# A change to a kernel

A Trainium2 kernel in raw Bass. Each change is traced through the code before it is run; then its result is given, and at the end why.

## The inputs

From the reference program:

~~~python
D_MODEL = 1024
BATCH = 1
SEQ = 1024
DEPTH = 1
MEM_LEN = 256
SB_HEADS = 8
SB_HEAD_DIM = D_MODEL // 16
SB_WIDTH = SB_HEADS * SB_HEAD_DIM
SB_BLOCK = 128
RET_HEADS = 4
RET_QK_DIM = D_MODEL // 8
RET_V_DIM = 2 * RET_QK_DIM
RET_QK_WIDTH = RET_HEADS * RET_QK_DIM
RET_V_WIDTH = RET_HEADS * RET_V_DIM
RET_CHUNK = 128
ROPE_BASE = 10000.0
N_BRANCHES = 2
OFF_SB_Q = 0
OFF_SB_K = OFF_SB_Q + SB_WIDTH
OFF_SB_V = OFF_SB_K + SB_WIDTH
OFF_RET_Q = OFF_SB_V + SB_WIDTH
OFF_RET_K = OFF_RET_Q + RET_QK_WIDTH
OFF_RET_V = OFF_RET_K + RET_QK_WIDTH
OFF_RET_G = OFF_RET_V + RET_V_WIDTH
OFF_GATE = OFF_RET_G + RET_V_WIDTH
IN_WIDTH = OFF_GATE + N_BRANCHES * D_MODEL
MEM_HEADS = 4
MEM_HEAD_DIM = D_MODEL // MEM_HEADS
FFN_HIDDEN = -(-8 * D_MODEL // (3 * 256)) * 256
DN_ALPHA = (2.0 * DEPTH) ** 0.25
DN_BETA = (8.0 * DEPTH) ** -0.25
LN_EPS = 1e-5
kernel_name = "hybrid_stickbreak_retention_deepnorm"
_drawn_inputs = setup_inputs
def setup_inputs(seed: int = 0) -> dict:
    key = jax.random.key(seed)
    ks = jax.random.split(key, 24)
    nrm = lambda k, shape: jax.random.normal(k, shape, jnp.float32)
    def dense(k, fan_in, fan_out, scale=1.0):
        return nrm(k, (DEPTH, fan_in, fan_out)) * (fan_in ** -0.5) * scale
    gain = lambda k: 1.0 + 0.02 * nrm(k, (DEPTH, D_MODEL))
    bias = lambda k, n: 0.02 * nrm(k, (DEPTH, n))
    col_scale = jnp.concatenate([
        jnp.ones((OFF_SB_V,), jnp.float32),
        jnp.full((SB_WIDTH,), DN_BETA, jnp.float32),
        jnp.ones((2 * RET_QK_WIDTH,), jnp.float32),
        jnp.full((RET_V_WIDTH,), DN_BETA, jnp.float32),
        jnp.ones((RET_V_WIDTH + N_BRANCHES * D_MODEL,), jnp.float32)])
    mem_kv_scale = jnp.concatenate([jnp.ones((D_MODEL,), jnp.float32),
                                    jnp.full((D_MODEL,), DN_BETA, jnp.float32)])
    return {
        "x": nrm(ks[0], (BATCH, SEQ, D_MODEL)),
        "mem": nrm(ks[1], (BATCH, MEM_LEN, D_MODEL)),
        "w_in": dense(ks[2], D_MODEL, IN_WIDTH) * col_scale,
        "b_gate": bias(ks[3], N_BRANCHES * D_MODEL),
        "w_sb_o": dense(ks[4], SB_WIDTH, D_MODEL),
        "w_ret_o": dense(ks[5], RET_V_WIDTH, D_MODEL),
        "w_mix_o": dense(ks[6], D_MODEL, D_MODEL, DN_BETA),
        "ln1_g": gain(ks[7]),
        "ln1_b": bias(ks[8], D_MODEL),
        "w_mem_q": dense(ks[9], D_MODEL, D_MODEL),
        "w_mem_kv": dense(ks[10], D_MODEL, 2 * D_MODEL) * mem_kv_scale,
        "w_mem_o": dense(ks[11], D_MODEL, D_MODEL, DN_BETA),
        "ln2_g": gain(ks[12]),
        "ln2_b": bias(ks[13], D_MODEL),
        "w_ffn_in": dense(ks[14], D_MODEL, 2 * FFN_HIDDEN, DN_BETA),
        "w_ffn_out": dense(ks[15], FFN_HIDDEN, D_MODEL, DN_BETA),
        "ln3_g": gain(ks[16]),
        "ln3_b": bias(ks[17], D_MODEL),
    }
def setup_inputs(seed=0):
    import zlib
    import numpy as np
    out = dict(_drawn_inputs(seed))
    spreads = {}
    factors = {'b_gate': 38.346,
     'ln1_g': 7.769,
     'ln1_b': 8.092,
     'ln2_g': 7.929,
     'ln2_b': 7.542,
     'ln3_g': 8.162,
     'ln3_b': 8.212}
    for name, (base, spread) in spreads.items():
        noise = np.random.default_rng([zlib.crc32(name.encode()), seed]).standard_normal(out[name].shape)
        drawn = base * np.exp(spread * noise) if base else spread * noise
        out[name] = __import__('jax').numpy.asarray(drawn.astype(out[name].dtype))
    for name, factor in factors.items():
        out[name] = (out[name] * factor).astype(out[name].dtype)
    return out
~~~

## The kernel

This version passes the check below. Parts that the changes do not touch are left out, as marked.

~~~python
from contextlib import ExitStack
import numpy as np
import concourse.bass as bass
from concourse import mybir
ALU = mybir.AluOpType
ACT = mybir.ActivationFunctionType
F32 = mybir.dt.float32
F32R = mybir.dt.float32r
AX_X = mybir.AxisListType.X
P = 128
D = 1024
SEQ = 1024
HALF = 512
# ... lines 14 to 18 left out
RET_HEADS, RET_QK, RET_V = 4, 128, 256
# ... lines 20 to 26 left out
QT = SEQ // P
# ... lines 28 to 34 left out
def f32(ap):
    return ap.bitcast(F32)
def half(hf):
    return slice(hf * HALF, (hf + 1) * HALF)
def layer_program(nc, xT, memT, stream8, stream7, params, rope, consts, outT):
    ctx = ExitStack()
    with ctx:
        def sem(name):
            return ctx.enter_context(nc.semaphore(name))
# ... lines 44 to 56 left out
        with ExitStack() as st:
            rq_hi, rq_lo = sb(st, "rq_hi", [P, SEQ], F32R), sb(st, "rq_lo", [P, SEQ], F32R)
            rk_hi, rk_lo = sb(st, "rk_hi", [P, SEQ], F32R), sb(st, "rk_lo", [P, SEQ], F32R)
            rv_hi, rv_lo = sb(st, "rv_hi", [P, QT, RET_V], F32R), sb(st, "rv_lo", [P, QT, RET_V], F32R)
            tmp_a, tmp_b = sb(st, "tmp_a", [P, SEQ]), sb(st, "tmp_b", [P, SEQ])
            rope_sb = sb(st, "rope_sb", [P, 2, SEQ])
            rp_hi, rp_lo = sb(st, "rp_hi", [P, 2, HALF], F32R), sb(st, "rp_lo", [P, 2, HALF], F32R)
            ro_hi, ro_lo = sb(st, "ro_hi", [P, 2, HALF], F32R), sb(st, "ro_lo", [P, 2, HALF], F32R)
            rs_hi, rs_lo = sb(st, "rs_hi", [P, 2, HALF], F32R), sb(st, "rs_lo", [P, 2, HALF], F32R)
            r_mean2, r_rstd = sb(st, "r_mean2", [P, HALF]), sb(st, "r_rstd", [P, HALF])
            silu_g = sb(st, "silu_g", [P, 2, SEQ])
# ... lines 68 to 97 left out
                hidden = sb(s2, "hidden", [P, SEQ])
        with ExitStack() as st:
            y_out = sb(st, "y_out", [P, KT, SEQ])
        with ExitStack() as st:
            mem_raw = sb(st, "mem_raw", [P, KT, MEM])
            mem_hi, mem_lo = sb(st, "mem_hi", [P, KT, MEM], F32R), sb(st, "mem_lo", [P, KT, MEM], F32R)
            mk_hi, mk_lo = sb(st, "mk_hi", [P, 2, MEM], F32R), sb(st, "mk_lo", [P, 2, MEM], F32R)
            mv_T = sb(st, "mv_T", [P, 2, MEM])
            mv_hi, mv_lo = sb(st, "mv_hi", [P, 2, MEM_DIM], F32R), sb(st, "mv_lo", [P, 2, MEM_DIM], F32R)
            with ExitStack() as s2:
                ln_mean2, ln_rstd = sb(s2, "ln_mean2", [P, SEQ]), sb(s2, "ln_rstd", [P, SEQ])
                ln_t = sb(s2, "ln_t", [P, 4, HALF])
                ln_x = sb(s2, "ln_x", [P, 4, HALF])
            with ExitStack() as s2:
                mq_hi, mq_lo = sb(s2, "mq_hi", [P, 2, SEQ], F32R), sb(s2, "mq_lo", [P, 2, SEQ], F32R)
                prob = [sb(s2, f"prob{hf}", [P, 4, MEM]) for hf in range(2)]
                pT_hi = [sb(s2, f"pT_hi{hf}", [P, 2, HALF], F32R) for hf in range(2)]
                pT_lo = [sb(s2, f"pT_lo{hf}", [P, 2, HALF], F32R) for hf in range(2)]
                neg_max, row_sum, inv_sum = ([sb(s2, f"{n}{hf}", [P, 4]) for hf in range(2)]
                                             for n in ("neg_max", "row_sum", "inv_sum"))
        unit = ctx.enter_context(nc.psum_tensor("unit", [P, 2, SEQ], F32))
        aux = ctx.enter_context(nc.psum_tensor("aux", [P, 4, HALF], F32))
        w_loaded = [sem(f"w_loaded{s}") for s in range(2)]
        w_hi_done, w_split, chunk_started = sem("w_hi_done"), sem("w_split"), sem("chunk_started")
        one_ready = sem("one_ready")
        consts_loaded, consts_ready = sem("consts_loaded"), sem("consts_ready")
        x_loaded = [sem(f"x_loaded{j}") for j in range(4)]
        x_hi_done, x_split = sem("x_hi_done"), sem("x_split")
        unit_ready = sem("unit_ready")
        unit_drained = [sem(f"unit_drained{s}") for s in range(2)]
        rope_loaded, rope_products, rotated, rot_hi, rot_split = (
            sem(n) for n in ("rope_loaded", "rope_products", "rotated", "rot_hi", "rot_split"))
# ... lines 130 to 137 stand in the diff
        ret_hi_done, ret_split = sem("ret_hi_done"), sem("ret_split")
        stick_consts, neg_loaded = sem("stick_consts"), sem("neg_loaded")
        gate_half_ready, gate_half_made = sem("gate_half_ready"), sem("gate_half_made")
        sqkv_hi, stick_scanned, w_ready, wt_ready, wt_hi, wt_split, sbo_ready, sbo_stored = (
            sem(n) for n in ("sqkv_hi", "stick_scanned", "w_ready", "wt_ready", "wt_hi", "wt_split",
                             "sbo_ready", "sbo_stored"))
        sbo_hi_done, sbo_split, branch_summed = sem("sbo_hi_done"), sem("sbo_split"), sem("branch_summed")
        mem_loaded, mem_hi_done, mem_split = sem("mem_loaded"), sem("mem_hi_done"), sem("mem_split")
        mkq_hi, s_ready, max_ready, neg_ready, exp_done, inv_ready, prob_ready = (
            sem(n) for n in ("mkq_hi", "s_ready", "max_ready", "neg_ready", "exp_done", "inv_ready", "prob_ready"))
        turn_ready, turn_hi, turn_split = sem("turn_ready"), sem("turn_hi"), sem("turn_split")
        silu_read, hid_hi, hid_lo = sem("silu_read"), sem("hid_hi"), sem("hid_lo")
        scaled_odd, y_ready, out_stored = sem("scaled_odd"), sem("y_ready"), sem("out_stored")
        class Norm:
            def __init__(self, tag):
                (self.a_hi, self.a_split, self.summed, self.first_half, self.added, self.last_summed, self.stat_hi,
                 self.stat_sq, self.sqr_hi, self.stat_split, self.sums_taken, self.mean_sq, self.var, self.std,
                 self.rstd, self.centered, self.scaled, self.affine, self.hi, self.done) = (
                    sem(f"{tag}_{n}") for n in (
                        "a_hi", "a_split", "summed", "first_half", "added", "last_summed", "stat_hi", "stat_sq",
                        "sqr_hi", "stat_split", "sums_taken", "mean_sq", "var", "std", "rstd", "centered", "scaled",
                        "affine", "hi", "done"))
        n1, n2, n3 = Norm("n1"), Norm("n2"), Norm("n3")
        block = ctx.enter_context(nc.Block())
        @block.sync
        def _(sp):
            sp.dma_start(ident[:], consts[0]).then_inc(consts_loaded, 16)
            sp.dma_start(causal[:], consts[1]).then_inc(consts_loaded, 16)
            sp.dma_start(par[:], params).then_inc(consts_loaded, 16)
            def stream(source, first, chunk, count, width):
                with sp.Fori(0, count // 2) as i:
                    for s in range(2):
# ... lines 170 to 185 left out
        def _(pool):
            def split(chunk, count, width):
                with pool.Fori(0, count // 2) as i:
                    for s in range(2):
# ... lines 190 to 195 left out
                        pool.tensor_tensor(w_lo[s][:, 0:width], w_raw[:, s, 0:width], f32(w_hi[s][:, 0:width]),
                                           ALU.subtract).then_inc(w_split, 1)
            pool.memset(one[:], 1.0).then_inc(one_ready, 1)
            pool.wait_ge(one_ready, 1)
            for s in range(2):
# ... lines 201 to 204 left out
                pool.tensor_tensor(w_lo[s][:], w_raw[:, s, :], f32(w_hi[s][:]), ALU.subtract).then_inc(w_split, 1)
            def single(c):
# ... lines 207 to 212 left out
                pool.tensor_tensor(w_lo[s][:], w_raw[:, s, :], f32(w_hi[s][:]), ALU.subtract).then_inc(w_split, 1)
            def normed_lo(m, qs):
                for q in qs:
                    hf, k = divmod(q, KT)
                    pool.wait_ge(m.hi, q + 1)
                    pool.tensor_tensor(x_lo[:, k, half(hf)], ln_x[:, q % 4, :], f32(x_hi[:, k, half(hf)]), ALU.subtract
# ... lines 219 to 238 left out
        def _(pe):
# ... lines 240 to 248 left out
                last = None
                for k in range(kts):
                    if arrived:
                        pe.wait_ge(arrived, before + k + 1)
                    if mid and k == kts // 2:
                        mid()
                    wk = slice((w0 + k) * P, (w0 + k + 1) * P)
                    for j, (out, cols) in enumerate(outs):
                        first = k == 0
                        x = pe.matmul(out, w_hi[s][:, wk], lo[:, k, cols], start=first, stop=False,
                                      skip_group_check=True)
                        if k == 0 and j == 0 and w0 == 0 and begins:
                            x.then_inc(chunk_started, 1)
                        pe.matmul(out, w_hi[s][:, wk], hi[:, k, cols], start=False, stop=False,
                                  skip_group_check=True)
                        last = pe.matmul(out, w_lo[s][:, wk], hi[:, k, cols], start=False, stop=(k == kts - 1),
                                         skip_group_check=True)
                return last
            def halves(u):
                return [(u[:, h * HALF:(h + 1) * HALF], slice(h * HALF, (h + 1) * HALF)) for h in range(2)]
            with pe.Fori(0, RET_HEADS) as h:
                def proj(k, c, arrived=None):
                    u = free_unit(U_RET, RU, h, k)
                    project(h * 6 + c, c % 2, halves(u), x_hi, x_lo, arrived=arrived).then_inc(unit_ready, 1)
                def turn_v(k, source):
                    u = free_unit(U_RET, RU, h, k)
                    for b in range(QT):
                        t = pe.transpose(u[:, b * P:(b + 1) * P], source[:, b * P:(b + 1) * P], ident[:])
                    t.then_inc(unit_ready, 1)
                pe.wait_ge(consts_ready, 2)
                proj(0, 0, x_split)
                proj(1, 1)
                proj(2, 2)
# ... lines 282 to 290 stand in the diff
                    triple(z, rk_hi[:, kb * P:(kb + 1) * P], rk_lo[:, kb * P:(kb + 1) * P],
                           rq_hi[:, q0:q0 + n], rq_lo[:, q0:q0 + n], True, True).then_inc(rz_ready, 1)
                def values(t):
                    hf, kb, q0, n = ret_tile(t)
                    u = unit[:, (7 + hf) % 2, :]
                    if kb == 0:
                        free_unit(U_RET, RU, h, 7 + hf)
                    pe.wait_ge(rp_split, h * 12 + (t + 1))
                    last_kb = 3 if hf == 0 else 7
                    for e in range(2):
                        c0 = e * HALF + q0 - hf * HALF
                        x = triple(u[:, c0:c0 + n], rv_hi[:, kb, e * P:(e + 1) * P], rv_lo[:, kb, e * P:(e + 1) * P],
                                   rp_hi[:, t % 2, 0:n], rp_lo[:, t % 2, 0:n], kb == 0, kb == last_kb)
                    if kb == last_kb:
                        x.then_inc(unit_ready, 1)
                def norm_sums(hf):
                    pe.wait_ge(rs_split, h * 2 + (hf + 1))
                    pe.wait_ge(ret_centered, h * 2 + hf)
                    for b, (hi, lo) in enumerate(((ro_hi, ro_lo), (rs_hi, rs_lo))):
                        for e in range(2):
                            pe.matmul(aux[:, 2 + b, :], ret_ones[:], lo[:, e, :], start=(e == 0), stop=False,
                                      skip_group_check=True)
# ... lines 313 to 326 stand in the diff
                u = free_unit(U_GRET, 2, n, 0)
                project(n * 2 + CH_GRET, 0, halves(u), x_hi, x_lo).then_inc(unit_ready, 1)
                u = free_unit(U_GRET, 2, n, 1)
                project(n * 2 + (CH_GRET + 1), 1, halves(u), ret_hi, ret_lo, arrived=ret_split).then_inc(unit_ready, 1)
            pe.wait_ge(stick_consts, 4)
            with pe.Fori(0, SB_PAIRS // 2) as i:
                for pp in range(2):
                    def sbu(k):
                        return free_unit(U_SB + SU * pp, 2 * SU, i, k)
                    def drained(k):
                        pe.wait_ge(unit_drained[k % 2], i * SU + (U_SB + SU * pp) // 2 + (k // 2 + 1))
                    def count(per_pair, k):
                        return i * (2 * per_pair) + (per_pair * pp + k)
                    for k in range(3):
                        c = 4 * pp + k
                        u = sbu(k)
                        project(i * 8 + (CH_SB + c), c % 2, halves(u), x_hi, x_lo).then_inc(unit_ready, 1)
                    drained(1)
                    u = sbu(3)
                    for b in range(QT):
                        t = pe.transpose(u[:, b * P:(b + 1) * P], sv_T[:, b * P:(b + 1) * P], ident[:])
                    t.then_inc(unit_ready, 1)
                    drained(0)
                    drained(2)
                    def logits(s):
                        qt, hd, n = stick_step(s)
                        q, rows = slice(qt * P, (qt + 1) * P), slice(hd * SB_DIM, (hd + 1) * SB_DIM)
                        u = sbu(4 + s)
                        for c0 in range(0, n, HALF):
                            c1 = min(n, c0 + HALF)
                            triple(u[:, c0:c1], sq_hi[rows, q], sq_lo[rows, q], sk_hi[rows, c0:c1], sk_lo[rows, c0:c1],
                                   True, False)
                        pe.matmul(u[:, n - P:n], ident_r[:], neg_r[:], start=False, stop=True,
# ... lines 360 to 544 left out
                    as_normed(n2, chunk, first, begins=False)
                with pe.Fori(0 if part else 1, kts) as j:
                    for g in range(2):
                        u = free_unit(first, 2, j, g)
                        project(j * 2 + (chunk + g), g, halves(u), x_hi, x_lo).then_inc(unit_ready, 1)
                chunk, first, tiles = chunk + 2 * kts, first + 2 * kts, tiles + kts
                pe.wait_ge(hid_lo, tiles)
                residual(n3, chunk, first, kts, None, part == 2)
                chunk, first = chunk + 8, first + 8
        @block.scalar
        def _(act):
            for j in range(4):
                act.dma_start(acc[:, 2 * j:2 * j + 2, :],
                              xT[2 * j * P:(2 * j + 2) * P, :].rearrange("(a p) t -> p a t", p=P)
                              ).then_inc(x_loaded[j], 16)
            for k in range(KT):
                act.wait_ge(x_loaded[k // 2], 16)
                act.activation(x_hi[:, k, :], acc[:, k, :], ACT.Copy).then_inc(x_hi_done, 1)
            with act.Fori(0, RET_HEADS) as h:
                def ready(k):
                    act.wait_ge(unit_ready, h * RU + (U_RET + k + 1))
                for w in range(2):
                    act.wait_ge(rotated, h * 2 + w)
                    act.dma_start(rope_sb[:].rearrange("p a t -> p (a t)"),
                                  rope[bass.ds(h * 2 + w, 1)].rearrange("a p t -> p (a t)")).then_inc(rope_loaded, 16)
                    act.wait_ge(rotated, h * 2 + (w + 1))
                    act.activation((rq_hi, rk_hi)[w][:], tmp_a[:], ACT.Copy).then_inc(rot_hi, 1)
                ready(2)
                act.wait_ge(rot_split, h * 2 + 2)
                act.activation(tmp_a[:], unit[:, 0, :], ACT.Copy).then_inc(unit_drained[0], 1)
                ready(3)
                act.activation(tmp_b[:], unit[:, 1, :], ACT.Copy).then_inc(unit_drained[1], 1)
                ready(4)
# ... lines 578 to 603 stand in the diff
                        diags += 1
                        if n > a:
                            act.wait_ge(diag_masked, h * 8 + diags)
# ... lines 607 to 619 stand in the diff
            with act.Fori(0, KT) as n:
                act.wait_ge(unit_ready, n * 2 + (U_GRET + 1))
                act.wait_ge(unit_drained[1], n + U_GRET // 2)
                act.activation(gate_ret[:], unit[:, 0, :], ACT.Sigmoid, bias=par[:, bass.ds(n + 56, 1)]
                               ).then_inc(unit_drained[0], 1)
            act.wait_ge(unit_drained[1], U_SB // 2)
            act.dma_start(neg[:], consts[2]).then_inc(neg_loaded, 16)
            with act.Fori(0, SB_PAIRS // 2) as i:
                for pp in range(2):
                    def ready(k):
                        act.wait_ge(unit_ready, i * (2 * SU) + (U_SB + SU * pp + k + 1))
                    def count(per_pair, k):
                        return i * (2 * per_pair) + (per_pair * pp + k)
                    ready(0)
                    act.activation(sq_hi[:], unit[:, 0, :], ACT.Copy, scale=SB_DIM ** -0.5).then_inc(sqkv_hi, 1)
                    ready(1)
                    act.activation(sv_T, unit[:, 1, :], ACT.Copy).then_inc(unit_drained[1], 1)
                    ready(2)
                    act.activation(sk_hi[:], unit[:, 0, :], ACT.Copy).then_inc(sqkv_hi, 1)
                    ready(3)
                    act.activation(sv_hi[:].rearrange("p b d -> p (b d)"), unit[:, 1, :], ACT.Copy).then_inc(sqkv_hi, 1)
                    def split_w(s):
                        qt, hd, n = stick_step(s)
                        act.wait_ge(wt_ready, count(16, s + 1))
                        act.activation(wT_hi[:, s % 2, 0:n], aux[:, 0:2, :].rearrange("p b t -> p (b t)")[:, 0:n],
                                       ACT.Copy).then_inc(wt_hi, 1)
                    def store(s):
                        qt, hd, n = stick_step(s)
                        two = qt // 2
                        act.wait_ge(sbo_ready, count(4, two + 1))
                        for hd in range(2):
                            act.activation(sb_out[hd * SB_DIM:(hd + 1) * SB_DIM, bass.ds(i * 2 + pp, 1),
                                                  two * 2 * P:(two + 1) * 2 * P].rearrange("p a t -> p (a t)"),
                                           aux[0:SB_DIM, 2, hd * 2 * P:(hd + 1) * 2 * P], ACT.Copy
                                           ).then_inc(sbo_stored, 1)
                    for s in range(19):
                        if 2 <= s <= 17:
                            split_w(s - 2)
                        if s < 16:
                            qt, hd, n = stick_step(s)
                            slot = s % 2
                            ready(4 + s)
                            act.activation(beta[:, s % 2, 0:n], unit[:, slot, 0:n], ACT.Sigmoid)
                            act.wait_ge(w_ready, count(16, s))
                            act.activation(stick[:, SEQ - n:SEQ], unit[:, slot, 0:n], ACT.Sigmoid, scale=-1.0
# ... lines 665 to 673 left out
            for k in range(4):
                act.wait_ge(sbo_stored, 8 * SB_PAIRS)
                act.activation(sbo_hi[:, k, :], sb_out[:, k, :], ACT.Copy).then_inc(sbo_hi_done, 1)
# ... lines 677 to 682 left out
            def split_a(m, before, value):
                for k in range(KT):
                    act.wait_ge(before, value(k))
                    act.activation(a_hi[:, k, :], acc[:, k, :], ACT.Copy).then_inc(m.a_hi, 1)
            def statistics(m, first, by_drain, between=None):
                def half_block(i, j, hf):
# ... lines 689 to 691 left out
                    act.activation(st_hi[hf][:], r, ACT.Copy).then_inc(m.stat_hi, 1)
                    act.activation(sqr[hf][:], r, ACT.Square).then_inc(m.stat_sq, 1)
# ... lines 694 to 700 left out
                def mean_square(hf):
                    act.wait_ge(m.sums_taken, 2 * KT - 1 + hf)
                    act.activation(ln_mean2[:, half(hf)], aux[:, hf, :], ACT.Square).then_inc(m.mean_sq, 1)
                def root(hf):
                    act.wait_ge(m.var, hf + 1)
                    act.activation(ln_mean2[:, half(hf)], ln_rstd[:, half(hf)], ACT.Sqrt).then_inc(m.std, 1)
# ... lines 707 to 714 left out
                mean_square(0)
# ... lines 716 to 720 left out
                root(0)
                mean_square(1)
                if between:
                    between[1]()
                root(1)
            def layer_norm(m, which, between=None):
                for q in range(2 * KT):
# ... lines 728 to 731 left out
                    if which == 2:
# ... lines 733 to 736 left out
                        act.activation(y_out[:, k, half(hf)], ln_t[:, q % 4, :], ACT.Identity, scale=g, bias=b
# ... lines 738 to 742 left out
                    act.activation(ln_x[:, q % 4, :], ln_t[:, q % 4, :], ACT.Identity, scale=g, bias=b
                                   ).then_inc(m.affine, 1)
                    act.wait_ge(m.affine, q + 1)
                    act.activation(x_hi[:, k, half(hf)], ln_x[:, q % 4, :], ACT.Copy).then_inc(m.hi, 1)
# ... lines 747 to 750 left out
            def split_memory():
                act.wait_ge(mem_loaded, 16)
                for k in range(0, KT, 4):
                    act.activation(mem_hi[:, k:k + 4, :], mem_raw[:, k:k + 4, :], ACT.Copy).then_inc(mem_hi_done, 4)
# ... lines 755 to 757 left out
            def keys(h, k):
                act.wait_ge(unit_ready, h * XU + k)
                act.activation(mk_hi[:], mem_unit(0), ACT.Copy, scale=MEM_DIM ** -0.5).then_inc(mkq_hi, 1)
            def mem_values(h, k, s):
                act.wait_ge(unit_ready, h * XU + k)
                act.activation(mv_T[:], mem_unit(s), ACT.Copy).then_inc(unit_drained[s], 1)
            def queries_and_v(h, k):
                act.wait_ge(unit_ready, h * XU + k)
                act.activation(mq_hi[:, 0, :], unit[:, 0, :], ACT.Copy).then_inc(mkq_hi, 1)
                act.wait_ge(turn_ready, h * 3 + 4)
                act.activation(mv_hi[:], aux[:, 0:2, 0:MEM_DIM], ACT.Copy).then_inc(turn_hi, 1)
                act.wait_ge(unit_ready, h * XU + (k + 1))
                act.activation(mq_hi[:, 1, :], unit[:, 1, :], ACT.Copy).then_inc(mkq_hi, 1)
            def mem_head(h, more):
# ... lines 772 to 779 left out
                def split_p(hf):
                    act.wait_ge(turn_ready, h * 3 + (hf + 2))
                    act.activation(pT_hi[hf][:], aux[:, 2 * hf:2 * hf + 2, :], ACT.Copy).then_inc(turn_hi, 1)
                def store(hf, k):
# ... lines 784 to 786 left out
                    act.activation(r, unit[:, k % 2, :].rearrange("p (a t) -> p a t", a=2), ACT.Copy
# ... lines 788 to 801 left out
            for k in range(2):
                act.wait_ge(unit_ready, U_MEM + k + 2)
                act.activation(mq_hi[:, k, :], unit[:, 1 - k, :], ACT.Copy).then_inc(mkq_hi, 1)
            mem_values(0, U_MEM + 4, 1)
            act.wait_ge(turn_ready, 1)
            act.activation(mv_hi[:], aux[:, 0:2, 0:MEM_DIM], ACT.Copy).then_inc(turn_hi, 1)
# ... lines 808 to 814 left out
            for part, kts in enumerate(FFN_PARTS):
                with act.Fori(0, kts) as j:
                    act.wait_ge(unit_ready, j * 2 + (first + 1))
                    act.activation(silu_h[:], unit[:, 0, :], ACT.Silu).then_inc(unit_drained[0], 1)
                    act.wait_ge(unit_drained[1], j + (first // 2 + 1))
                    act.activation(a_hi[:, bass.ds(j, 1), :].rearrange("p a t -> p (a t)"), hidden[:], ACT.Copy
                                   ).then_inc(hid_hi, 1)
                first, tiles = first + 2 * kts + 8, tiles + kts
            statistics(n3, first - 8, True)
            layer_norm(n3, 2)
        @block.vector
        def _(dve):
            dve.memset(f32(ret_ones[:]), 1.0 / RET_V).then_inc(consts_ready, 1)
            dve.memset(f32(ln_ones[:]), 1.0 / D)
            dve.wait_ge(consts_loaded, 48)
            for k in range(KT):
                dve.wait_ge(x_hi_done, k + 1)
                dve.tensor_tensor(x_lo[:, k, :], acc[:, k, :], f32(x_hi[:, k, :]), ALU.subtract).then_inc(x_split, 1)
                if k == 0:
                    dve.memset(diag[:], 0.0).then_inc(consts_ready, 1)
            with dve.Fori(0, RET_HEADS) as h:
                def ready(k):
                    dve.wait_ge(unit_ready, h * RU + (U_RET + k + 1))
                for w in range(2):
                    u = unit[:, w, :]
                    ready(w)
                    dve.wait_ge(rope_loaded, h * 32 + 16 * (w + 1))
                    if w:
                        dve.wait_ge(rot_split, h * 2 + 1)
                    dve.tensor_tensor(tmp_a[:], u, rope_sb[:, 0, :], ALU.mult).then_inc(rope_products, 1)
                    dve.tensor_tensor(tmp_b[0:64, :], u[64:128, :], rope_sb[64:128, 1, :], ALU.mult
                                      ).then_inc(rope_products, 1)
                    dve.tensor_tensor(tmp_b[64:128, :], u[0:64, :], rope_sb[0:64, 1, :], ALU.mult
                                      ).then_inc(unit_drained[w], 1)
                    dve.wait_ge(rope_products, h * 4 + 2 * (w + 1))
                    dve.wait_ge(unit_drained[w], h * 5 + 1)
                    dve.tensor_tensor(tmp_a[:], tmp_a[:], tmp_b[:], ALU.add).then_inc(rotated, 1)
# ... lines 852 to 874 stand in the diff
                                             op0=ALU.add, op1=ALU.subtract).then_inc(r_var, 1)
                    dve.tensor_tensor(wide, f32(ro_hi[:]), aux[:, 2:3, :].to_broadcast([P, 2, HALF]), ALU.subtract
# ... lines 877 to 889 stand in the diff
                    if a:
                        dve.wait_ge(rp_split, h * 12 + t)
                        dve.wait_ge(rz_ready, h * 12 + (t + 1))
                        dve.tensor_tensor(diag[:], aux[:, t % 2, 0:P], causal[:], ALU.mult).then_inc(diag_masked, 1)
                        dve.wait_ge(diag_masked, h * 8 + (diags + 1))
                        dve.tensor_copy(rp_hi[:, t % 2, 0:P], diag[:]).then_inc(diag_hi, 1)
                        dve.wait_ge(diag_hi, h * 8 + (diags + 1))
                        dve.tensor_tensor(rp_lo[:, t % 2, 0:P], diag[:], f32(rp_hi[:, t % 2, 0:P]), ALU.subtract
                                          ).then_inc(diag_lo if n > a else rp_split, 1)
                        diags += 1
                    if n > a:
                        tiles_hi += 1
# ... lines 902 to 912 stand in the diff
                    r = acc[:, bass.ds(h * 2 + e, 1), :].rearrange("p a t -> p (a t)")
                    dve.tensor_tensor(r, r, silu_g[:, e, :], ALU.mult).then_inc(ret_gated, 1)
            for k in range(KT):
                dve.wait_ge(ret_hi_done, k + 1)
                dve.tensor_tensor(ret_lo[:, k, :], acc[:, k, :], f32(ret_hi[:, k, :]), ALU.subtract).then_inc(ret_split, 1)
            with dve.Fori(0, KT) as n:
                dve.wait_ge(unit_ready, n * 2 + (U_GRET + 2))
                dve.wait_ge(unit_drained[0], n + (U_GRET // 2 + 1))
                dve.tensor_tensor(acc[:, bass.ds(n, 1), :].rearrange("p a t -> p (a t)"), unit[:, 1, :], gate_ret[:],
                                  ALU.mult).then_inc(unit_drained[1], 1)
            dve.memset(stick[:, SEQ:SEQ + 1], 1.0).then_inc(stick_consts, 1)
            dve.tensor_copy(ident_r[:], ident[:]).then_inc(stick_consts, 1)
            dve.wait_ge(neg_loaded, 16)
            dve.tensor_copy(neg_r[:], neg[:]).then_inc(stick_consts, 2)
            with dve.Fori(0, SB_PAIRS // 2) as i:
                for pp in range(2):
                    def count(per_pair, k):
                        return i * (2 * per_pair) + (per_pair * pp + k)
                    dve.wait_ge(sqkv_hi, count(3, 1))
                    dve.scalar_tensor_tensor(out=sq_lo[:], in0=unit[:, 0, :], scalar=SB_DIM ** -0.5, in1=f32(sq_hi[:]),
                                             op0=ALU.mult, op1=ALU.subtract).then_inc(unit_drained[0], 1)
                    dve.wait_ge(sqkv_hi, count(3, 2))
                    dve.tensor_tensor(sk_lo[:], unit[:, 0, :], f32(sk_hi[:]), ALU.subtract).then_inc(unit_drained[0], 1)
                    dve.wait_ge(sqkv_hi, count(3, 3))
                    dve.tensor_tensor(sv_lo[:].rearrange("p b d -> p (b d)"), unit[:, 1, :],
                                      f32(sv_hi[:].rearrange("p b d -> p (b d)")), ALU.subtract
                                      ).then_inc(unit_drained[1], 1)
                    for s in range(18):
                        if s >= 2:
                            r = s - 2
                            qt, hd, n = stick_step(r)
                            dve.wait_ge(wt_hi, count(16, r + 1))
                            dve.tensor_tensor(wT_lo[:, r % 2, 0:n], aux[:, 0:2, :].rearrange("p b t -> p (b t)")[:, 0:n],
                                              f32(wT_hi[:, r % 2, 0:n]), ALU.subtract).then_inc(wt_split, 1)
# ... lines 947 to 956 left out
            for k in range(4):
                dve.wait_ge(sbo_hi_done, k + 1)
                dve.tensor_tensor(sbo_lo[:, k, :], sb_out[:, k, :], f32(sbo_hi[:, k, :]), ALU.subtract
# ... lines 960 to 974 left out
            def split_a(m):
                for k in range(KT):
                    dve.wait_ge(m.a_hi, k + 1)
                    dve.tensor_tensor(a_lo[:, k, :], acc[:, k, :], f32(a_hi[:, k, :]), ALU.subtract
                                      ).then_inc(m.a_split, 1)
            def residual(m, first, add_x, stats):
                def stat_split(r, hf, c):
                    dve.wait_ge(m.stat_sq, c)
                    dve.tensor_tensor(st_lo[hf][:], r, f32(st_hi[hf][:]), ALU.subtract)
                    dve.tensor_copy(sqr_hi[hf][:], sqr[hf][:]).then_inc(m.sqr_hi, 1)
                    dve.wait_ge(m.sqr_hi, c)
                    dve.tensor_tensor(sqr_lo[hf][:], sqr[hf][:], f32(sqr_hi[hf][:]), ALU.subtract
# ... lines 987 to 1002 left out
                def variance(hf):
                    dve.wait_ge(m.mean_sq, hf + 1)
                    dve.scalar_tensor_tensor(out=ln_rstd[:, half(hf)], in0=aux[:, 2 + hf, :], scalar=EPS,
                                             in1=ln_mean2[:, half(hf)], op0=ALU.add, op1=ALU.subtract
# ... lines 1007 to 1038 left out
                deviation(m, 0)
                variance(1)
            def deviation(m, hf):
                dve.wait_ge(m.std, hf + 1)
                dve.reciprocal(ln_rstd[:, half(hf)], ln_mean2[:, half(hf)]).then_inc(m.rstd, 1)
            def layer_norm(m, last, between=None):
                for q in range(2 * KT):
# ... lines 1046 to 1048 left out
                    if q == KT:
                        deviation(m, 1)
# ... lines 1051 to 1053 left out
                    dve.tensor_tensor(t, acc[:, k, half(hf)], aux[:, hf, :], ALU.subtract).then_inc(m.centered, 1)
# ... lines 1055 to 1061 left out
            for k in range(0, KT, 4):
                dve.wait_ge(mem_hi_done, k + 4)
                dve.tensor_tensor(mem_lo[:, k:k + 4, :], mem_raw[:, k:k + 4, :], f32(mem_hi[:, k:k + 4, :]),
                                  ALU.subtract).then_inc(mem_split, 4)
            def keys(h):
                dve.wait_ge(mkq_hi, h * 3 + 1)
                dve.scalar_tensor_tensor(out=mk_lo[:], in0=unit[:, 0, :].rearrange("p (a t) -> p a t", a=2)[:, :, 0:MEM],
                                         scalar=MEM_DIM ** -0.5, in1=f32(mk_hi[:]), op0=ALU.mult, op1=ALU.subtract
                                         ).then_inc(unit_drained[0], 1)
            def queries_and_v(h):
                dve.wait_ge(mkq_hi, h * 3 + 2)
                dve.tensor_tensor(mq_lo[:, 0, :], unit[:, 0, :], f32(mq_hi[:, 0, :]), ALU.subtract
                                  ).then_inc(unit_drained[0], 1)
                dve.wait_ge(turn_hi, h * 3 + 1)
                dve.tensor_tensor(mv_lo[:], aux[:, 0:2, 0:MEM_DIM], f32(mv_hi[:]), ALU.subtract).then_inc(turn_split, 1)
                dve.wait_ge(mkq_hi, h * 3 + 3)
                dve.tensor_tensor(mq_lo[:, 1, :], unit[:, 1, :], f32(mq_hi[:, 1, :]), ALU.subtract
                                  ).then_inc(unit_drained[1], 1)
            def mem_head(h, more):
# ... lines 1081 to 1096 left out
                def split_p(hf):
                    dve.wait_ge(turn_hi, h * 3 + (hf + 2))
                    dve.tensor_tensor(pT_lo[hf][:], aux[:, 2 * hf:2 * hf + 2, :], f32(pT_hi[hf][:]), ALU.subtract
# ... lines 1100 to 1111 left out
            for k in range(2):
                dve.wait_ge(mkq_hi, k + 2)
                dve.tensor_tensor(mq_lo[:, k, :], unit[:, 1 - k, :], f32(mq_hi[:, k, :]), ALU.subtract
                                  ).then_inc(unit_drained[1 - k], 1)
            dve.wait_ge(turn_hi, 1)
            dve.tensor_tensor(mv_lo[:], aux[:, 0:2, 0:MEM_DIM], f32(mv_hi[:]), ALU.subtract).then_inc(turn_split, 1)
# ... lines 1118 to 1124 left out
            for part, kts in enumerate(FFN_PARTS):
                with dve.Fori(0, kts) as j:
# ... lines 1127 to 1131 left out
                    dve.tensor_tensor(a_lo[:, bass.ds(j, 1), :].rearrange("p a t -> p (a t)"), hidden[:],
                                      f32(a_hi[:, bass.ds(j, 1), :].rearrange("p a t -> p (a t)")), ALU.subtract
# ... lines 1134 to 1139 left out
    hf, kb = (0, t) if t < 4 else (1, t - 4)
# ... lines 1141 to 1218 left out
~~~

## The check

Each version is built for the chip and then run in the instruction-level simulator with its race detector on. The run must end, and the outputs must be finite and agree with the reference within bounds. A version can fail by a data race, a semaphore race, a deadlock, NaN or inf, wrong values, a read of memory that it has not written, or a refusal by the build. The simulator fills memory that was never written with NaN and refuses most reads of bytes that still belong to an earlier tile.

## Change 1, to the kernel above

~~~diff
--- before.py
+++ after.py
@@ -130,8 +130,8 @@
         rv_hi_done = sem("rv_hi_done")
         rz_ready, rp_hi_done, diag_masked, diag_hi, diag_lo, rp_split = (
             sem(n) for n in ("rz_ready", "rp_hi_done", "diag_masked", "diag_hi", "diag_lo", "rp_split"))
-        ro_copied, rs_hi_done, rs_split, norm_ready = (
-            sem(n) for n in ("ro_copied", "rs_hi_done", "rs_split", "norm_ready"))
+        ro_copied, ro_lo_done, rs_split, norm_ready = (
+            sem(n) for n in ("ro_copied", "ro_lo_done", "rs_split", "norm_ready"))
         r_mean_sq, r_var, r_std, r_rstd_ready, ret_centered, ret_whole, ret_normed, ret_gated = (
             sem(n) for n in ("r_mean_sq", "r_var", "r_std", "r_rstd_ready", "ret_centered", "ret_whole",
                              "ret_normed", "ret_gated"))
@@ -282,9 +282,8 @@
                 proj(3, 3)
                 pe.wait_ge(unit_drained[0], h * 5 + 2)
                 turn_v(4, tmp_a)
-                proj(5, 4)
                 pe.wait_ge(unit_drained[1], h * 5 + 2)
-                turn_v(6, tmp_b)
+                turn_v(5, tmp_b)
                 def score(t):
                     hf, kb, q0, n = ret_tile(t)
                     z = aux[:, t % 2, 0:n]
@@ -313,14 +312,16 @@
                             x = pe.matmul(aux[:, 2 + b, :], ret_ones[:], hi[:, e, :], start=False, stop=(e == 1),
                                           skip_group_check=True)
                     x.then_inc(norm_ready, 1)
-                pe.wait_ge(unit_drained[0], h * 5 + 4)
                 pe.wait_ge(rot_split, h * 2 + 2)
                 score(0)
                 for t in range(1, 12):
                     score(t)
+                    if t == 1:
+                        proj(6, 4)
                     values(t - 1)
+                    if t == 9:
+                        norm_sums(0)
                 values(11)
-                norm_sums(0)
                 proj(9, 5)
                 norm_sums(1)
             with pe.Fori(0, KT) as n:
@@ -578,26 +579,29 @@
                 act.activation(rv_hi[:, :, 0:P], unit[:, 0, :].rearrange("p (b d) -> p b d", d=P), ACT.Copy
                                ).then_inc(rv_hi_done, 1)
                 ready(5)
-                act.wait_ge(ret_gated, h * 2)
-                act.activation(silu_g[:, 0, :], unit[:, 1, :], ACT.Silu).then_inc(unit_drained[1], 1)
-                ready(6)
-                act.activation(rv_hi[:, :, P:2 * P], unit[:, 0, :].rearrange("p (b d) -> p b d", d=P), ACT.Copy
+                act.activation(rv_hi[:, :, P:2 * P], unit[:, 1, :].rearrange("p (b d) -> p b d", d=P), ACT.Copy
                                ).then_inc(rv_hi_done, 1)
-                def split_output(hf):
+                def copy_output(hf):
                     ready(7 + hf)
-                    u = unit[:, (7 + hf) % 2, :]
                     act.wait_ge(ret_centered, h * 2 + hf)
                     act.wait_ge(norm_ready, h * 2 + hf)
-                    act.activation(ro_hi[:].rearrange("p e t -> p (e t)"), u, ACT.Copy).then_inc(ro_copied, 1)
-                    act.activation(tmp_b[:], u, ACT.Square).then_inc(ro_copied, 1)
-                def deviation(hf):
+                    act.activation(ro_hi[:].rearrange("p e t -> p (e t)"), unit[:, (7 + hf) % 2, :], ACT.Copy
+                                   ).then_inc(ro_copied, 1)
+                def square_output(hf):
+                    act.activation(tmp_b[:], unit[:, (7 + hf) % 2, :], ACT.Square).then_inc(ro_copied, 1)
+                def mean_square(hf):
                     act.wait_ge(norm_ready, h * 2 + (hf + 1))
                     act.wait_ge(r_rstd_ready, h * 2 + hf)
                     act.activation(r_mean2[:], aux[:, 2, :], ACT.Square).then_inc(r_mean_sq, 1)
+                def root(hf):
                     act.wait_ge(r_var, h * 2 + (hf + 1))
                     act.activation(r_mean2[:], r_rstd[:], ACT.Sqrt).then_inc(r_std, 1)
                 diags = 0
                 for t in range(12):
+                    if t == 2:
+                        ready(6)
+                        act.wait_ge(ret_gated, h * 2)
+                        act.activation(silu_g[:, 0, :], unit[:, 0, :], ACT.Silu).then_inc(unit_drained[0], 1)
                     hf, kb, q0, n = ret_tile(t)
                     a = P if q0 == kb * P else 0
                     if a:
@@ -607,13 +611,18 @@
                     if n > a:
                         act.wait_ge(rz_ready, h * 12 + (t + 1))
                         act.activation(rp_hi[:, t % 2, a:n], aux[:, t % 2, a:n], ACT.Copy).then_inc(rp_hi_done, 1)
-                    if t == 3:
-                        split_output(0)
-                deviation(0)
-                split_output(1)
+                    if t == 4:
+                        copy_output(0)
+                    if t == 5:
+                        square_output(0)
+                mean_square(0)
+                copy_output(1)
+                square_output(1)
+                root(0)
                 ready(9)
                 act.activation(silu_g[:, 1, :], unit[:, 1, :], ACT.Silu).then_inc(unit_drained[1], 1)
-                deviation(1)
+                mean_square(1)
+                root(1)
             for k in range(KT):
                 act.wait_ge(ret_gated, 2 * RET_HEADS)
                 act.activation(ret_hi[:, k, :], acc[:, k, :], ACT.Copy).then_inc(ret_hi_done, 1)
@@ -852,23 +861,25 @@
                     dve.wait_ge(rot_hi, h * 2 + (w + 1))
                     dve.tensor_tensor((rq_lo, rk_lo)[w][:], tmp_a[:], f32((rq_hi, rk_hi)[w][:]), ALU.subtract
                                       ).then_inc(rot_split, 1)
-                for k, e in ((4, 0), (6, 1)):
+                for e in range(2):
                     dve.wait_ge(rv_hi_done, h * 2 + (e + 1))
-                    dve.tensor_tensor(rv_lo[:, :, e * P:(e + 1) * P], unit[:, 0, :].rearrange("p (b d) -> p b d", d=P),
-                                      f32(rv_hi[:, :, e * P:(e + 1) * P]), ALU.subtract).then_inc(unit_drained[0], 1)
-                def split_output(hf):
-                    u = unit[:, (7 + hf) % 2, :]
-                    dve.wait_ge(ro_copied, h * 4 + 2 * (hf + 1))
-                    dve.tensor_tensor(ro_lo[:].rearrange("p e t -> p (e t)"), u,
+                    dve.tensor_tensor(rv_lo[:, :, e * P:(e + 1) * P], unit[:, e, :].rearrange("p (b d) -> p b d", d=P),
+                                      f32(rv_hi[:, :, e * P:(e + 1) * P]), ALU.subtract).then_inc(unit_drained[e], 1)
+                def output_lo(hf):
+                    dve.wait_ge(ro_copied, h * 4 + (2 * hf + 1))
+                    dve.tensor_tensor(ro_lo[:].rearrange("p e t -> p (e t)"), unit[:, (7 + hf) % 2, :],
                                       f32(ro_hi[:].rearrange("p e t -> p (e t)")), ALU.subtract
-                                      ).then_inc(unit_drained[(7 + hf) % 2], 1)
-                    dve.tensor_copy(rs_hi[:].rearrange("p e t -> p (e t)"), tmp_b[:]).then_inc(rs_hi_done, 1)
-                    dve.wait_ge(rs_hi_done, h * 2 + (hf + 1))
+                                      ).then_inc(ro_lo_done, 1)
+                def square_hi(hf):
+                    dve.wait_ge(ro_copied, h * 4 + (2 * hf + 2))
+                    dve.tensor_copy(rs_hi[:].rearrange("p e t -> p (e t)"), tmp_b[:]).then_inc(unit_drained[(7 + hf) % 2], 1)
+                def square_lo(hf):
+                    dve.wait_ge(unit_drained[(7 + hf) % 2], h * 5 + (4 + hf))
                     dve.tensor_tensor(rs_lo[:].rearrange("p e t -> p (e t)"), tmp_b[:],
                                       f32(rs_hi[:].rearrange("p e t -> p (e t)")), ALU.subtract).then_inc(rs_split, 1)
-                def normalise(hf):
+                wide = tmp_a[:].rearrange("p (e t) -> p e t", e=2)
+                def center(hf):
                     m = h * 2 + (hf + 1)
-                    wide = tmp_a[:].rearrange("p (e t) -> p e t", e=2)
                     dve.wait_ge(ret_normed, h * 2 + hf)
                     dve.wait_ge(r_mean_sq, m)
                     dve.scalar_tensor_tensor(out=r_rstd[:], in0=aux[:, 3, :], scalar=EPS, in1=r_mean2[:],
@@ -877,13 +888,15 @@
                                       ).then_inc(ret_centered, 1)
                     dve.wait_ge(ret_centered, m)
                     dve.tensor_tensor(wide, wide, f32(ro_lo[:]), ALU.add).then_inc(ret_whole, 1)
+                def scale(hf):
+                    m = h * 2 + (hf + 1)
                     dve.wait_ge(r_std, m)
                     dve.reciprocal(r_rstd[:], r_mean2[:]).then_inc(r_rstd_ready, 1)
                     dve.wait_ge(r_rstd_ready, m)
                     dve.wait_ge(ret_whole, m)
                     dve.tensor_tensor(acc[:, bass.ds(h * 2, 2), hf * HALF:(hf + 1) * HALF], wide,
                                       r_rstd[:, None, :].to_broadcast([P, 2, HALF]), ALU.mult).then_inc(ret_normed, 1)
-                tiles_hi = diags = pure_diags = 0
+                tiles_hi = diags = 0
                 for t in range(12):
                     hf, kb, q0, n = ret_tile(t)
                     a = P if q0 == kb * P else 0
@@ -902,11 +915,19 @@
                         dve.wait_ge(rp_hi_done, h * 10 + tiles_hi)
                         dve.tensor_tensor(rp_lo[:, t % 2, a:n], aux[:, t % 2, a:n], f32(rp_hi[:, t % 2, a:n]),
                                           ALU.subtract).then_inc(rp_split, 1)
-                    if t == 3:
-                        split_output(0)
-                normalise(0)
-                split_output(1)
-                normalise(1)
+                    if t == 5:
+                        output_lo(0)
+                    if t == 6:
+                        square_hi(0)
+                    if t == 7:
+                        square_lo(0)
+                center(0)
+                output_lo(1)
+                square_hi(1)
+                square_lo(1)
+                scale(0)
+                center(1)
+                scale(1)
                 dve.wait_ge(ret_normed, h * 2 + 2)
                 dve.wait_ge(unit_drained[1], h * 5 + 5)
                 for e in range(2):
~~~

### Trace

**Step 1. Hunks in order.**
- Semaphores: `rs_hi_done` goes and `ro_lo_done` comes.
- PE prologue: the gate projection leaves place 5, `turn_v(5, tmp_b)` takes unit 5 (slot 1), and `proj(6, 4)` becomes unit 6 (slot 0).
- PE main: the wait `unit_drained[0] >= h*5+4` is dropped. `proj(6, 4)` goes after `score(1)`, and `norm_sums(0)` goes after `values(8)`.
- ACT head: `rv_hi`'s second half reads `unit[:, 1, :]`. `split_output` becomes `copy_output` and `square_output`; `deviation` becomes `mean_square` and `root`. The first silu moves to t == 2 and reads slot 0.
- ACT tail: copy at t == 4, square at t == 5, and a new order for hf 1.
- DVE: `rv_lo` reads slot e. `split_output` becomes `output_lo`, `square_hi`, `square_lo`; `normalise` becomes `center`, `scale`. hf 0 runs at t = 5, 6, 7.

**Step 2. Names.** `rs_hi_done` was waited on only in the removed `split_output`, so no printed wait is left behind. `ro_lo_done` is incremented and never waited on, which is harmless. `pure_diags` is dropped from the initialiser; no printed line uses it.

**Step 3. Drain counts per head.**
- Slot 0: rope w=0 (1), the ACT copy to `tmp_a` (2), `rv_lo` e=0 (3), silu of unit 6 (4), `square_hi(1)` (5).
- Slot 1: rope w=1 (1), the ACT copy to `tmp_b` (2), `rv_lo` e=1 (3), `square_hi(0)` (4), silu of unit 9 (5).

Five each still match `h * 5`. `square_lo(hf)` waits for `h * 5 + (4 + hf)`: slot 1 at 4 for hf 0, slot 0 at 5 for hf 1, each its own `square_hi`. Could the ACT increment on slot 0 swap with a DVE one? The silu waits `ready(6)`, and unit 6 may start only once unit 4 is drained, count 3. The order is fixed.

**Step 4. Does the dropped PE wait leave `rv_lo` unprotected?** `values(0)` waits `rp_split >= h*12+1`. DVE issues that increment after both `rv_lo` subtracts, which themselves waited on `rv_hi_done`. The VectorE queue is FIFO, so `rv_hi` and `rv_lo` exist by then. Closed.

**Step 5. Deadlock, PE against ACT.** At t = 1 PE runs `score(1)`, then `proj(6)` (needs slot 0 at h*5+3, DVE `rv_lo` e=0, already ahead in DVE's order), then `values(0)`. ACT reaches t == 2 after tiles 0 and 1, which need `rz_ready` 1 and 2; both precede `proj(6)`. `values(4)` needs slot 0 at h*5+4, the silu, which needs `ready(6)` and `ret_gated >= h*2` from the previous head. ACT's `copy_output(0)` at t == 4 needs unit 7, finished by `values(3)` after `score(4)`, with `rp_split` 4 from DVE's t = 3. No cycle.

**Step 6. Deadlock in the tail.** `norm_sums(0)` after `values(8)` waits `rs_split >= h*2+1`, produced at DVE t = 7. `mean_square(0)` follows; `center(0)` needs `r_mean_sq`; `copy_output(1)` needs `ret_centered >= h*2+1`, which `center(0)` gives. `output_lo(1)` and the square steps need `ro_copied` 3 and 4, both issued on ACT before `root(0)`; `root(0)` needs only `r_var`. `scale(0)` then gets `r_std`. It proceeds.

**Step 7. Aux banks.** `score(t)` writes bank t % 2 after `values(t-2)` waited for tile t-2's `rp_split`. `norm_sums(0)` writes aux 2 and 3 after `ret_centered >= h*2`, and the last readers in the previous head precede that increment. Closed.

**Step 8. Statistics buffers.** `mean_square(1)` overwrites `r_mean2` after `r_rstd_ready >= h*2+1`. `center(1)` overwrites `r_rstd` and `tmp_a` after `ret_normed >= h*2+1`. `square_output(1)` overwrites `tmp_b` after `norm_ready >= h*2+1`, which follows `square_lo(0)` through `rs_split`. These hold.

**Step 9. Do ACT and DVE meet in one PSUM bank?** Formerly DVE waited `ro_copied, h * 4 + 2 * (hf + 1)`, that is, for both the copy and the Square, before reading the unit. Now `output_lo` waits `ro_copied, h * 4 + (2 * hf + 1)`: the copy alone. Take h = 0, hf = 1. ACT issues `copy_output(1)` (`ro_copied` to 3) and right behind it `act.activation(tmp_b[:], unit[:, (7 + hf) % 2, :], ACT.Square)`, reading slot 0, 1024 fp32, two banks on all 128 partitions. DVE, released at 3, runs `tensor_tensor(ro_lo..., unit[:, (7 + hf) % 2, :], ...)` over the same two banks. Nothing makes one wait for the other: the square waits on nothing, and DVE's next wait, for 4, comes after its read.

hf = 0 has the same gap. ACT's Square follows tile 5's `rp_hi`; DVE's `output_lo(0)` follows tile 5's `rp_lo`, held only by `ro_copied` 1 and `rp_hi_done`. Both touch slot 1, unordered.

Both are reads. The Trainium skill's PSUM page says ScalarE and VectorE reading one bank and quadrant together raise a collision, reads against reads included, and the readers mostly get wrong data. The kernel's tile loop respects this: ACT waits `diag_masked` before reading other columns of the bank DVE is reading, though no data passes between those columns.

**Step 10. A second unordered pair.** `center(0)` ends with the add that reads `f32(ro_lo[:])`, incrementing `ret_whole`. `output_lo(1)`, next on DVE, overwrites `ro_lo` after waiting only `ro_copied` 3, which ACT ties to `ret_centered`, not `ret_whole`. Before, `normalise(0)` waited `ret_whole` first. It is write after read on one FIFO engine; the Trainium skill does not say that such a pair is unsafe, though the kernel guards others like it (`rot_split` before `tmp_a` is rewritten). Weaker than step 9.

**Step 11. Remaining reads.** `silu_g[:, 0, :]` is ready before `unit_drained[1]` reaches h*5+5, because the unit 9 silu follows on ACT's FIFO. Slot 1's unit 9 waits `square_hi(0)`, which follows both the Square and `output_lo(0)`. The chunk order 0 to 5 is kept; the loader's waits are left out.

**Step 12. Weighing.** Counts, liveness and values hold. The fault is step 9: ACT's Square and DVE's `output_lo` on the same PSUM banks with nothing ordering them, reached first at h = 0, hf = 0, and overlapping almost surely at hf = 1. The forecast is a data race of the PSUM bank kind; the doubt is whether the checker counts two reads.

Verdict before the run: it fails with a data race (chance of passing: 22 in 100).

### Result

The version failed with a data race.

~~~text
PsumBankConflict: PSUM bank conflict (core 0): DVE READ(unit) and the earlier Activation READ(unit) both use PSUM bank 2, partitions 0-31, and nothing orders them: the earlier instruction is Activation instruction #28 and engine DVE is only synchronized with Activation instructions through #27.
Prior Instruction I-5522 : ACT Activation out=[dt.float32@tmp_b_set:[[1024, 128], [1, 1024]]] in=[dt.float32@unit_set+1024:[[2048, 128], [1, 1024]], 0, 1, 0] func=ActivationFunctionType.Square  update:S[ro_copied]++1
Current Instruction I-6973 : DVE TensorTensor wait:S[ro_copied]>=R[DVE_tmp_6970] out=[dt.float32r@ro_lo_set:[[1024, 128], [1, 1024]]] in=[dt.float32@unit_set+1024:[[2048, 128], [1, 1024]], dt.float32@ro_hi_set:[[1024, 128], [1, 1024]]] op=AluOpType.subtract  update:S[ro_lo_done]++1
~~~

## Trying a fix

Step 9 found it: Activation #28 is the Square, the read at unit_set+1024 makes it slot 1, hf 0, and DVE is synchronized only through #27. `square_output` must wait for the otherwise unused `ro_lo_done`, covering both halves. `output_lo` also gets step 10's `ret_whole` guard.

~~~diff
--- before.py
+++ after.py
@@ -589,4 +589,5 @@
                                    ).then_inc(ro_copied, 1)
                 def square_output(hf):
+                    act.wait_ge(ro_lo_done, h * 2 + (hf + 1))
                     act.activation(tmp_b[:], unit[:, (7 + hf) % 2, :], ACT.Square).then_inc(ro_copied, 1)
                 def mean_square(hf):
@@ -867,4 +868,5 @@
                                       f32(rv_hi[:, :, e * P:(e + 1) * P]), ALU.subtract).then_inc(unit_drained[e], 1)
                 def output_lo(hf):
+                    dve.wait_ge(ret_whole, h * 2 + hf)
                     dve.wait_ge(ro_copied, h * 4 + (2 * hf + 1))
                     dve.tensor_tensor(ro_lo[:].rearrange("p e t -> p (e t)"), unit[:, (7 + hf) % 2, :],
~~~

Copy, `output_lo` and Square now read each output one after another. At t == 5 DVE needs only ACT's earlier copy and tile 5's `rp_hi`; in the tail `center(0)` needs `mean_square(0)`, already issued, so no cycle forms. `ro_lo_done` and `ret_whole` each rise twice per head, matching `h * 2`. The new `ret_whole` wait looks only at earlier DVE work. The remaining risk is a second fault in the reordered tail or a left-out line. Chance of passing: 86 in 100.

The patched version passed the check.

The run confirms the order from copy to `output_lo` to Square for both halves, within the simulator; the patched version was not run on a chip. The patch cures the fault. It gives up the Square running beside `output_lo`, which one bank never allowed. Raising the `ro_copied` wait in `output_lo` to `h * 4 + (2 * hf + 2)` is another place to mend by the printed lines. The `ret_whole` guard was not run alone, so its need is unproven.

## Why change 1 failed

The deciding rule is on the Trainium skill's PSUM page: two engines on one bank and quadrant must be ordered, reads included. Before the change, DVE's wait for `h * 4 + 2 * (hf + 1)` covered the copy and the Square.

A chip can be harmed wherever the two reads overlap: the page measured ScalarE reads against VectorE reads raising `PSUM_COLLISION`, with mostly wrong data.

The trace in hindsight. The forecast was right, and by the real cause. Step 9 decided it: it set the weakened `ro_copied` wait against the unguarded Square and named the hf = 0 pair, which is the one reported.

Steps 3, 5 and 11 lean on `free_unit`, whose body is left out.

The result settles step 12's doubt: the checker does count two reads. The hf = 1 overlap was not reached in the failing version, because the run stopped at hf = 0. Step 10's second pair, `ro_lo` rewritten with no wait on `ret_whole`, was not reported. The patched version guards it with `dve.wait_ge(ret_whole, h * 2 + hf)`; whether that pair alone would fail was not run.

To carry over. When a wait that covered two increments of one semaphore is lowered to cover the first, check what the instruction behind the second still touches: if it reads or writes a PSUM bank and quadrant that the released engine also accesses, the two still need an order, even when both only read.
